# A change to a kernel

A Trainium2 kernel in Tile for eight cores. Each change is traced through the code before it is run; then its result is given, and at the end why.

## The inputs

From the reference program:

~~~python
D_MODEL = 1024
BATCH = 1
SEQ = 1024
DEPTH = 2
N_META = 16
GRID_W = 64
N_MIXERS = 3
RMS_EPS = 1e-6
NA_HEADS = 16
NA_HEAD_DIM = D_MODEL // NA_HEADS
WIN_H = 8
WIN_W = 16
COL_QBLOCK = WIN_W
COL_KBLOCK = 2 * WIN_W
GQA_Q_HEADS = 16
GQA_KV_HEADS = 4
GQA_HEAD_DIM = D_MODEL // GQA_Q_HEADS
Q_BLOCK = 128
ROPE_THETA = 10000.0
ML_HEADS = 4
ML_QK_DIM = D_MODEL // (2 * ML_HEADS)
ML_V_DIM = D_MODEL // ML_HEADS
ML_CHUNK = 64
FFN_RAW = -(-8 * D_MODEL // 3)
FFN_HIDDEN = -(-FFN_RAW // 256) * 256
kernel_name = 'hybrid_natten_gqa_mlstm_encoder'
_drawn_inputs = setup_float32
def setup_float32(seed: int = 0) -> dict:
    key = jax.random.key(0)
    ks = jax.random.split(key, 24)
    f32 = jnp.float32
    n_a = len(range(0, DEPTH, N_MIXERS))
    n_b = len(range(1, DEPTH, N_MIXERS))
    n_c = len(range(2, DEPTH, N_MIXERS))
    def w(k, shape, fan_in):
        return jax.random.normal(k, shape, f32) * (fan_in ** -0.5)
    def gain(k, shape):
        return 1.0 + 0.05 * jax.random.normal(k, shape, f32)
    gqa_cols = (GQA_Q_HEADS + 2 * GQA_KV_HEADS) * GQA_HEAD_DIM
    ml_cols = 2 * ML_HEADS * ML_QK_DIM + 2 * ML_HEADS * ML_V_DIM + 4 * ML_HEADS
    ib = 0.1 * jax.random.normal(ks[15], (n_c, 2, ML_HEADS), f32)
    fb = jnp.linspace(3.0, 6.0, ML_HEADS, dtype=f32) + 0.1 * jax.random.normal(ks[16], (n_c, 2, ML_HEADS), f32)
    c_gate_bias = jnp.stack([ib[:, 0], fb[:, 0], ib[:, 1], fb[:, 1]], axis=1)
    return {
        'x': jax.random.normal(ks[0], (BATCH, SEQ, D_MODEL), f32),
        'meta_tokens': jax.random.normal(ks[1], (N_META, D_MODEL), f32),
        'norm_mix': gain(ks[2], (DEPTH, D_MODEL)),
        'norm_ffn': gain(ks[3], (DEPTH, D_MODEL)),
        'norm_final': gain(ks[4], (D_MODEL,)),
        'a_w_qkv': w(ks[5], (n_a, D_MODEL, 3 * D_MODEL), D_MODEL),
        'a_rel_bias': 0.5 * jax.random.normal(ks[6], (n_a, NA_HEADS, 2 * WIN_H - 1, 2 * WIN_W - 1), f32),
        'a_meta_bias': 0.1 * jax.random.normal(ks[7], (n_a, NA_HEADS, N_META), f32),
        'a_w_o': w(ks[8], (n_a, D_MODEL, D_MODEL), D_MODEL),
        'b_w_qkv': w(ks[9], (n_b, D_MODEL, gqa_cols), D_MODEL),
        'b_q_norm': gain(ks[10], (n_b, GQA_HEAD_DIM)),
        'b_k_norm': gain(ks[11], (n_b, GQA_HEAD_DIM)),
        'b_w_o': w(ks[12], (n_b, D_MODEL, D_MODEL), D_MODEL),
        'c_w_in': w(ks[13], (n_c, D_MODEL, ml_cols), D_MODEL),
        'c_gate_bias': c_gate_bias,
        'c_out_norm': gain(ks[14], (n_c, ML_HEADS * ML_V_DIM)),
        'c_w_o': w(ks[17], (n_c, ML_HEADS * ML_V_DIM, D_MODEL), ML_HEADS * ML_V_DIM),
        'ffn_w1': w(ks[18], (DEPTH, D_MODEL, FFN_HIDDEN), D_MODEL),
        'ffn_w3': w(ks[19], (DEPTH, D_MODEL, FFN_HIDDEN), D_MODEL),
        'ffn_w2': w(ks[20], (DEPTH, FFN_HIDDEN, D_MODEL), FFN_HIDDEN),
    }
def setup_float32(seed=0):
    import zlib
    import numpy as np
    out = dict(_drawn_inputs(seed))
    spreads = {}
    factors = {'norm_mix': 3.271, 'a_meta_bias': 8.0, 'b_q_norm': 8.0, 'b_k_norm': 8.0}
    for name, (base, spread) in spreads.items():
        noise = np.random.default_rng([zlib.crc32(name.encode()), seed]).standard_normal(out[name].shape)
        drawn = base * np.exp(spread * noise) if base else spread * noise
        out[name] = __import__('jax').numpy.asarray(drawn.astype(out[name].dtype))
    for name, factor in factors.items():
        out[name] = (out[name] * factor).astype(out[name].dtype)
    return out
def setup_inputs():
    return {k: jnp.asarray(v).astype(jnp.bfloat16) for k, v in setup_float32(0).items()}
~~~

## The kernel

This version passes the check below. Parts that the changes do not touch are left out, as marked.

~~~python
import numpy as np
import ml_dtypes
import concourse.bass as bass
from concourse import mybir
from concourse.masks import make_identity
ALL = ("core_a", "core_b", "hbm")
BF, FH, F32 = mybir.dt.bfloat16, mybir.dt.float16, mybir.dt.float32
ACTF = mybir.ActivationFunctionType
ALU = mybir.AluOpType
AX = mybir.AxisListType
GROUPS = [list(range(8))]
EPS = 1e-6
NP = (64, 66)
KS = (0, 8, 24, 32)
HALF_R0 = (0, 4)
HALF_NR = (11, 12)
HT = (128, 128, 96)
NEG = -1e30
def input_shard_spec():
    return {
        "meta_tokens": (ALL, None),
        "a_rel_bias": (None, ALL, None, None),
        "a_meta_bias": (None, ALL, None),
        "ffn_w1": (None, None, ALL),
        "ffn_w3": (None, None, ALL),
    }
# ... lines 27 to 57 left out
def kernel(tc, ins, outs):
# ... lines 59 to 62 left out
    tpad_dram = nc.dram_tensor("tpad", [2, 23, 63], BF)
    SYNC = mybir.DependencyInfo(mybir.DependencyClass.Sync, mybir.DependencyReason.DATA)
    NOSYNC = mybir.DependencyInfo(mybir.DependencyClass.NoSync, mybir.DependencyReason.DATA)
    ET = mybir.EngineType
    def after(later, earlier, info=SYNC):
        tc.add_manual_dep(later.ins, earlier.ins.name, info, reason="kernel order")
# ... lines 69 to 74 left out
    ):
        def written_order():
            cm = tc.manual_schedule(engines={ET.PE, ET.Activation, ET.DVE, ET.Pool, ET.SP})
            cm.__enter__()
            return cm
# ... lines 80 to 82 left out
        def mm(dtype=F32, n=512):
            return pmm.tile([128, n], dtype, name="mm", tag="mm")
        def sa_(dtype=F32, n=512):
            return ps1.tile([128, n], dtype, name="s1", tag="s1")
        def sb_(dtype=F32, n=512):
            return ps2.tile([128, n], dtype, name="s2", tag="s2")
        turn, single = [0], [False]
        def acc():
            if single[0]:
                return sa_()
            turn[0] ^= 1
            return mm() if turn[0] else sa_()
        boot = per.tile([128, 8, 1024], BF, name="boot", tag="wo")
# ... lines 96 to 99 left out
        gn = nat.tile([40, 128], BF, name="gn")
# ... lines 101 to 104 left out
        tpad = nat.tile([46, 63], BF, name="tpad_sb")
# ... lines 106 to 108 left out
        wa = nat.tile([128, 8, 3, 128], BF, name="wa", tag="wa")
        wsrc = ins["a_w_qkv"][0].rearrange("(k p) (s c) -> p k s c", p=128, s=3)
        def load_wa(s):
            return nc.sync.dma_start(out=wa[:, :, s, :], in_=wsrc[:, :, s, bass.ds(pid * 128, 128)])
        load_wa(2)
        load_wa(1)
        mbb = nat.tile([128, 2, 16], BF, name="mbb")
# ... lines 116 to 118 left out
        idf = per.tile([128, 128], F32, name="idf")
        make_identity(nc, idf[:])
        idb = per.tile([128, 128], BF, name="idb")
        nc.vector.tensor_copy(idb[:], idf[:])
        idh = per.tile([128, 128], FH, name="idh")
        nc.vector.tensor_copy(idh[:], idf[:])
        onesd = per.tile([128, 128], BF, name="onesd")
        nc.gpsimd.memset(onesd[:], 1.0 / 1024.0)
        epst = per.tile([128, 1], F32, name="epst")
        nc.gpsimd.memset(epst[:], EPS)
        qz = nat.tile([128, 2, 1040], FH, name="qz")
        nc.vector.memset(qz[64:128, 0, :], 0.0)
        nc.vector.memset(qz[0:64, 1, :], 0.0)
        hT = [per.tile([128, 8, n], F32, name=f"hT{p}") for p, n in enumerate(NP)]
        gT = per.tile([128, 40], F32, name="gT")
        xps = []
        for p in range(2):
            ps = pmm.tile([128, 512], BF, name="xps", tag="mm")
# ... lines 137 to 139 left out
        mps = ps1.tile([128, 64], BF, name="mps", tag="s1")
# ... lines 141 to 150 left out
        def vol(shape, size, name):
            t = wk.tile([128, size], FH, name=name, bufs=1)
            n = int(np.prod(shape))
            dims = " ".join("abc"[:len(shape)])
            return t[:, 0:n].rearrange(f"p ({dims}) -> p {dims}", **dict(zip("abc", shape)))
        class Norm:
            def __init__(self, p, gcol, n=None):
                self.p, self.n, self.gcol = p, n or NP[p], gcol
                self.sq = wk.tile([128, 8, NP[p]], BF, name=f"sq{p}", bufs=1)[:, :, 0:self.n]
                self.hg = wk.tile([128, 8, NP[p]], F32, name=f"hg{p}", bufs=1)[:, :, 0:self.n]
            def squares(self, g):
                ks = slice(4 * g, 4 * g + 4)
                nc.scalar.activation(self.sq[:, ks, :], hT[self.p][:, ks, 0:self.n], ACTF.Square)
                gv = gT[:, self.gcol + 4 * g:self.gcol + 4 * g + 4].unsqueeze(2).to_broadcast([128, 4, self.n])
                nc.gpsimd.tensor_tensor(self.hg[:, ks, :], hT[self.p][:, ks, 0:self.n], gv, op=ALU.mult)
            def rstd(self):
                n = self.n
                ss = mm()
                for k in range(8):
                    nc.tensor.matmul(ss[:, 0:n], lhsT=onesd[:], rhs=self.sq[:, k, :], start=k == 0, stop=k == 7)
                lg = wk.tile([128, NP[self.p]], F32, name=f"lg{self.p}", bufs=1)[:, 0:n]
                nc.scalar.activation(lg, ss[:, 0:n], ACTF.Ln, bias=epst[:])
                nc.scalar.activation(ss[:, 128:128 + n], lg, ACTF.Exp, scale=-0.5)
                self.rs = ss[:, 128:128 + n]
            def result(self):
                u = vol([8, self.n], 8 * NP[self.p], f"u{self.p}")
                self.last = nc.vector.tensor_tensor(u, self.hg, self.rs.unsqueeze(1).to_broadcast([128, 8, self.n]), op=ALU.mult)
                return u
        class FinalNorm(Norm):
            def __init__(self, p, gcol, n):
                super().__init__(p, gcol, n)
                self.hgb = vol([8, n], 8 * NP[p], f"u{p}").bitcast(BF)
            def squares(self, g):
                ks = slice(4 * g, 4 * g + 4)
                nc.scalar.activation(self.sq[:, ks, :], hT[self.p][:, ks, 0:self.n], ACTF.Square)
                gv = gT[:, self.gcol + 4 * g:self.gcol + 4 * g + 4].unsqueeze(2).to_broadcast([128, 4, self.n])
                nc.gpsimd.tensor_tensor(self.hgb[:, ks, :], hT[self.p][:, ks, 0:self.n], gv, op=ALU.mult)
            def rstd(self):
                ss = mm()
                for k in range(8):
                    nc.tensor.matmul(ss[0:64, 0:1], lhsT=self.sq[:, k, :], rhs=onesd[:, 0:1], start=k == 0, stop=k == 7)
                lg = wk.tile([64, 2], F32, name=f"lgt{self.p}", bufs=1)
                nc.scalar.activation(lg[:, 0:1], ss[0:64, 0:1], ACTF.Ln, bias=epst[0:64])
                nc.scalar.activation(lg[:, 1:2], lg[:, 0:1], ACTF.Exp, scale=-0.5)
                self.rt = lg[:, 1:2]
        def warm(tile_of, reps, cols=512):
            ps = tile_of()
            rhs = idb[:].unsqueeze(1).to_broadcast([128, cols // 128, 128])
            for _ in range(reps):
                nc.tensor.matmul(ps[:, 0:cols], lhsT=idb[:], rhs=rhs, start=True, stop=True)
        def new_uall():
            return per.tile([128, 2, 8, 8, 66], FH, name="uall", tag="uall")
        def send_u(cc, sem, uall, p, u):
            dst = uall[:, p, :, :, 0:u.shape[2]]
            inc = cc.remote_dma_broadcast_einops(dst, u, remote_sem=sem, repeat="R p k t -> S p R k t")
            cc.wait_inc(sem, inc, acquire=[dst])
        def send_heads(cc, sem, ain, ao):
            inc = cc.remote_dma_broadcast_einops(ain, ao, remote_sem=sem, rearrange="R p S t -> S p R t")
            cc.wait_inc(sem, inc, acquire=[ain])
        def project(uall, lhs, m, p, rh, n=None):
            n = n or NP[p]
            ps = acc()
            for k in range(8):
                nc.tensor.matmul(ps[0:m, 0:4 * n], lhsT=lhs(k), rhs=uall[:, p, 4 * rh:4 * rh + 4, k, 0:n],
                                 start=k == 0, stop=k == 7)
            return ps[0:m, 0:4 * n].rearrange("d (r t) -> d r t", t=n)
        def residual(norm, g, terms):
            p, n = norm.p, norm.n
            ps = acc()
            for m in range(4):
                tl = terms(4 * g + m)
                for i, (l, r) in enumerate(tl):
                    nc.tensor.matmul(ps[:, n * m:n * m + n], lhsT=l, rhs=r, start=i == 0, stop=i == len(tl) - 1)
                yield
            hv = hT[p][:, 4 * g:4 * g + 4, 0:n]
            nc.vector.tensor_tensor(hv, ps[:, 0:4 * n].rearrange("p (m t) -> p m t", t=n), hv, op=ALU.add)
            norm.squares(g)
        def run(gen):
            for _ in gen:
                pass
        def out_terms(w, ain):
            return lambda m: [(w[:, k, 128 * m:128 * m + 128], ain[:, k, :]) for k in range(8)]
        def down_terms(w2, ga):
            return lambda m: [(w2[0:HT[t], t, r, 128 * m:128 * m + 128], ga[0:HT[t], t, r, :]) for t in range(3) for r in range(8)]
        class Ffn:
            def __init__(self, uall, w13, sizes):
                self.uall, self.w13, self.sizes = uall, w13, sizes
                self.gt, self.ga = ([vol([3, 8, n], 24 * NP[p], f"{g}{p}") for p, n in enumerate(sizes)] for g in ("gt", "ga"))
            def group(self, p, t, rh):
                n = self.sizes[p]
                a = project(self.uall, lambda k: self.w13[:, k, 128 * t:128 * t + 128], 128, p, rh, n)
                b = project(self.uall, lambda k: self.w13[:, k, 448 + 128 * t:576 + 128 * t], 128, p, rh, n)
                s = wk.tile([128, 4, 66], F32, name="silu", bufs=2)
                e = nc.scalar.activation(s[:, :, 0:n], a, ACTF.Silu)
                nc.vector.tensor_tensor(self.gt[p][:, t, 4 * rh:4 * rh + 4, :], b, s[:, :, 0:n], op=ALU.mult)
                return e
            def last(self, p):
                n = self.sizes[p]
                gt = self.gt[p][:, 2]
                small = acc()
                for k in range(8):
                    for rh in range(2):
                        nc.tensor.matmul(small[64 * rh:64 * rh + 64, 0:4 * n], lhsT=self.w13[:, k, 256:320],
                                         rhs=self.uall[:, p, 4 * rh:4 * rh + 4, k, 0:n], start=k == 0, stop=k == 7)
                s = wk.tile([128, 4, 66], F32, name="silu", bufs=2)
                nc.scalar.activation(s[:, :, 0:n], small[:, 0:4 * n].rearrange("d (r t) -> d r t", t=n), ACTF.Silu)
                for rh in range(2):
                    o = 64 * rh
                    nc.vector.tensor_tensor(gt[64:96, 4 * rh:4 * rh + 4, :], small[o + 32:o + 64, 0:4 * n].rearrange("d (r t) -> d r t", t=n),
                                            s[o:o + 32, :, 0:n], op=ALU.mult)
                for rh in range(2):
                    ps = project(self.uall, lambda k: self.w13[:, k, 320:448], 128, p, rh, n)
                    s = wk.tile([128, 4, 66], F32, name="silu", bufs=2)
                    e = nc.scalar.activation(s[64:128, :, 0:n], ps[64:128], ACTF.Silu)
                    nc.vector.tensor_tensor(gt[0:64, 4 * rh:4 * rh + 4, :], ps[0:64], s[64:128, :, 0:n], op=ALU.mult)
                return e
            def send(self, cc, sem, p, part):
                sl, mp = ((slice(0, 2), 128), (slice(2, 3), 96))[part]
                ga, gt = self.ga[p][0:mp, sl], self.gt[p][0:mp, sl]
                inc = cc.remote_dma_broadcast_einops(ga, gt, remote_sem=sem, rearrange="R p a S t -> S p a R t")
                cc.wait_inc(sem, inc, acquire=[ga])
        def ffn_rest(f, first, load=None):
            groups = [(p, t, rh) for p in range(2) for t, rh in ((0, 0), (0, 1), (1, 0), (1, 1), (2, 1))][first:]
            with tc.collective(replica_groups=GROUPS, shared_outs=f.ga, sems=4) as cc:
                for p, t, rh in groups:
                    e = f.group(p, t, rh) if t < 2 else f.last(p)
                    if load:
                        load(e)
                    if t >= 1 and rh == 1:
                        f.send(cc, cc.sems[2 * p + t - 1], p, t - 1)
            nc.scalar.preload_act_table_set("natural_log_exp_and_others")
        def finish_mixer(cc, uall, up, norm, wo, ain1):
            f = Ffn(uall, up, (NP[0], norm.n))
            f.group(0, 0, 0)
            f.group(0, 0, 1)
            for g in range(2):
                run(residual(norm, g, out_terms(wo, ain1)))
            f.group(0, 1, 0)
            nc.scalar.preload_act_table_set("natural_log_exp_and_others")
            norm.rstd()
            send_u(cc, cc.sems[3], uall, 1, norm.result())
            return f
        def down(f, w2, gcol, between, behind, kind=Norm):
            n0, n1 = (kind(p, gcol, f.sizes[p]) for p in range(2))
            t0, t1 = down_terms(w2, f.ga[0]), down_terms(w2, f.ga[1])
            run(residual(n0, 0, t0))
            run(residual(n0, 1, t0))
            r = residual(n1, 0, t1)
            next(r)
            n0.rstd()
            between(0, n0)
            run(r)
            run(residual(n1, 1, t1))
            n1.rstd()
            between(1, n1)
            behind()
        def gated(gate, out, in_):
            d = nc.sync.dma_start(out=out, in_=in_)
            if gate is not None:
                after(d, gate)
            return d
        def up_loads(i):
            w = per.tile([128, 8, 704], BF, name=f"w13_{i}", tag="w13")
            w1, w3 = (ins[name][i].rearrange("(k p) f -> p k f", p=128) for name in ("ffn_w1", "ffn_w3"))
            parts = ((0, w1, 0, 288), (448, w3, 0, 256), (288, w3, 256, 96), (384, w1, 288, 64))
            return w, [(w[:, :, o:o + m], src[:, :, c:c + m]) for o, src, c, m in parts]
        def wo_loads(name, src):
            w = per.tile([128, 8, 1024], BF, name=name, tag="wo")
            sv = src[0].rearrange("(k p) f -> p k f", p=128)
            return w, [(w[:, k:k + 4], sv[:, k:k + 4]) for k in range(0, 8, 4)]
        def down_loads(i):
            w2 = per.tile([128, 3, 8, 1024], BF, name=f"w2_{i}", tag="w2")
            src = ins["ffn_w2"][i].rearrange("(r z) f -> z r f", z=352)
            return w2, ([(w2[:, t, r:r + 4], src[128 * t:128 * t + 128, r:r + 4]) for t in range(2) for r in (0, 4)]
                        + [(w2[0:64, 2], src[288:352]), (w2[64:96, 2], src[256:288])])
        uall = new_uall()
        tflip = nat.tile([46, 63], BF, name="tflip")
        nc.gpsimd.tensor_scalar(tflip[:], tpad[:, ::-1], -1.0, 0.0, op0=ALU.mult, op1=ALU.add)
        nc.sync.dma_start(out=tpad_dram[:, :, :].rearrange("h r c -> (h r) c"), in_=tflip[:])
        with tc.collective(replica_groups=GROUPS, shared_outs=[uall[:]], sems=2) as cc:
            norms = [Norm(p, 0) for p in range(2)]
            for p in range(2):
                for g in range(2):
                    norms[p].squares(g)
                if p == 0:
                    norms[0].rstd()
            norms[1].rstd()
            warm(sb_, 9)
            for p in range(2):
                u = norms[p].result()
                send_u(cc, cc.sems[p], uall, p, u)
        vch = [nat.tile([128, 4, n, 2, 128], FH, name=f"vch{n}") for n in (3, 4)]
        for t in vch:
            for h in range(2):
                nc.vector.memset(t[:, :, :, h, 64 * (1 - h):64 * (1 - h) + 64], 0.0)
        after(load_wa(0), norms[0].last)
        mexp = nat.tile([128, 2, 993], BF, name="mexp")
        td = tpad_dram[:, :, :]
        for a in range(8):
            src = bass.AP(td.tensor, (7 - a) * 63, [[1, 16], [1449, 2], [1, 993]])
            nc.sync.dma_start(out=mexp[16 * a:16 * a + 16, :, :], in_=src)
        msk = nat.tile([128, 3, 736], BF, name="msk")
        nc.sync.dma_start(out=msk[:], in_=mask_dram[:, :, :])
        nmb = nat.tile([128, 2, 16], BF, name="nmb")
        nc.gpsimd.tensor_scalar(nmb[:], mbb[:], -1.0, 0.0, op0=ALU.mult, op1=ALU.add)
        bia = nat.tile([128, 2, 4, 768], BF, name="bia")
        def bias_tile(eng, half, j, h):
            mv = mexp[:, h, :]
            v = (0, 1, 1, 2)[j]
            x0 = (16, 8, 8, 0)[j]
            nr = HALF_NR[half]
            i0 = 4 if half == 0 else 0
            off = 368 * half
            src = bass.AP(mv.tensor, mv.offset + i0 * 63 + 47 - x0, [mv.ap[0], [-8, 4], [63, nr], [-1, 8]])
            dst = bia[:, h, j, off:off + nr * 32].rearrange("p (g a b) -> p g a b", g=4, b=8)
            mk = msk[:, v, 352 * half:352 * half + nr * 32].rearrange("p (g a b) -> p g a b", g=4, b=8)
            eng.tensor_tensor(dst, src, mk, op=ALU.add)
        for half in range(2):
            for h in range(2):
                o = (352, 752)[half]
                nc.gpsimd.tensor_copy(bia[:, h, :, o:o + 16], nmb[:, h:h + 1, :].to_broadcast([128, 4, 16]))
        for half in range(2):
            for j in range(4):
                for h in range(2):
                    if half:
                        bias_tile(nc.gpsimd, half, j, h)
        kT = nat.tile([128, 1040], FH, name="kT")
        vT = [nat.tile([128, 8, nr, 8], FH, name=f"vT{i}") for i, nr in enumerate(HALF_NR)]
        vTm = nat.tile([128, 16], FH, name="vTm")
        dve_bias = [(0, j, h) for j in range(4) for h in range(2)]
        got0 = None
        for p in range(2):
            for s in (2, 1, 0):
                for rh in range(2):
                    ps = project(uall, lambda k: wa[:, k, s, :], 128, p, rh)
                    c0, m0 = 512 * p + 256 * rh, 1024 + 8 * rh
                    if s == 1:
                        nc.vector.tensor_copy(kT[:, c0:c0 + 256].rearrange("d (r c) -> d r c", c=64), ps[:, :, 0:64])
                        if p == 1:
                            nc.vector.tensor_copy(kT[:, m0:m0 + 8].rearrange("d (r c) -> d r c", c=2), ps[:, :, 64:66])
                    elif s == 0:
                        for h in range(2):
                            d = slice(64 * h, 64 * h + 64)
                            qv = qz[d, h, 512 * p:512 * p + 512].rearrange("d (j r c) -> d r j c", j=4, c=16)[:, 4 * rh:4 * rh + 4]
                            sv = ps[d, :, 0:64].rearrange("d r (j c) -> d r j c", c=16)
                            if h == 0:
                                nc.scalar.mul(qv, sv, -0.125)
                            else:
                                nc.vector.tensor_scalar(qv, sv, -0.125, None, op0=ALU.mult)
                            if p == 1:
                                nc.scalar.mul(qz[d, h, m0:m0 + 8].rearrange("d (r c) -> d r c", c=2), ps[d, :, 64:66], -0.125)
                    else:
                        for half in range(2):
                            rows = [(q, 8 * p + 4 * rh + q - HALF_R0[half]) for q in range(4)]
                            rows = [(q, i) for q, i in rows if 0 <= i < HALF_NR[half]]
                            if not rows:
                                continue
                            q0, i0, cnt = rows[0][0], rows[0][1], len(rows)
                            dv = vT[half][:, :, i0:i0 + cnt, :].rearrange("d g r c -> d r g c")
                            sv = ps[:, q0:q0 + cnt, 0:64].rearrange("d r (g c) -> d r g c", c=8)
                            cp = (nc.scalar.copy if half == 0 else nc.vector.tensor_copy)(dv, sv)
                            if p == 1 and rh == 0 and half == 0:
                                got0 = cp
                        if p == 1:
                            for _ in range(4):
                                bias_tile(nc.vector, *dve_bias.pop(0))
                            nc.scalar.copy(vTm[:, 8 * rh:8 * rh + 8].rearrange("d (r c) -> d r c", c=2), ps[:, :, 64:66])
        wo0, loads = wo_loads("wo_0", ins["a_w_o"])
        up0, l2 = up_loads(0)
        for o, i in loads + l2:
            gated(got0, o, i)
        w2, w2_loads = down_loads(0)
        chunks = (((0, 128), (128, 256), (256, 352)), ((0, 96), (96, 192), (192, 288), (288, 384)))
        def v_chunks(half, jj):
            vf = vT[half][:].rearrange("d g r c -> d (g r c)")
            vps = sb_(FH, 1024)
            nch = len(chunks[half])
            for j in (jj, jj + 1):
                base = KS[j] // 8 * HALF_NR[half] * 8
                for c, (c0, c1) in enumerate(chunks[half]):
                    o = (nch * (j - jj) + c) * 128
                    nc.tensor.transpose(vps[0:c1 - c0, o:o + 128], vf[:, base + c0:base + c1], idh[:])
                nc.tensor.transpose(vps[96:112, o:o + 128], vTm[:], idh[:])
            vv = vps[:, 0:256 * nch].rearrange("p (j c h d) -> p j c h d", c=nch, h=2, d=64)
            dst = vch[half][:, jj:jj + 2].rearrange("p j c h (a d) -> p j c (h a) d", d=64)[:, :, :, 0:4:3, :]
            rows = chunks[half][0][1]
            for j in range(2):
                nc.vector.tensor_copy(dst[0:rows, j, 0:nch - 1], vv[0:rows, j, 0:nch - 1])
                nc.scalar.copy(dst[0:112, j, nch - 1], vv[0:112, j, nch - 1])
        kgrid = kT[:, 0:1024].rearrange("d (r g c) -> d g r c", g=8, c=8)
        def new_ao(p, n=None):
            return vol([8, n or NP[p]], 8 * NP[p], f"ao{p}")
        def new_ain(p, n=None):
            return vol([8, n or NP[p]], 8 * NP[p], f"ain{p}")
        ao = [new_ao(p) for p in range(2)]
        ain = [new_ain(p) for p in range(2)]
        tiles = [(0, j, h) for j in range(4) for h in range(2)] + [(1, j, h) for j in range(4) for h in range(2)]
        tiles.insert(9, (2, 0, 0))
        tiles.insert(12, (2, 0, 1))
        flipped = nat.tile([128, 5, 4, 128], FH, name="flipped", tag="wa")
        turned = []
        ops, pts, mxs_, psbs, zs = {}, {}, {}, {}, {}
        def t_scores(i):
            half, j, h = tiles[i]
            ps = sa_()
            if half == 2:
                nc.tensor.matmul(ps[0:16, 0:16], lhsT=qz[:, h, 1024:1040], rhs=kT[:, 1024:1040], start=True, stop=True)
                np_, n, bias = 16, 16, nmb[0:16, h, :]
            else:
                nr, r0 = HALF_NR[half], HALF_R0[half]
                np_, n = 128, nr * 32 + 16
                lq = qz[:, h, 512 * half + 128 * j:512 * half + 128 * j + 128]
                nc.tensor.matmul(ps[:, 0:nr * 32], lhsT=lq, rhs=kgrid[:, KS[j] // 8:KS[j] // 8 + 4, r0:r0 + nr, :], start=True, stop=True)
                nc.tensor.matmul(ps[:, nr * 32:n], lhsT=lq, rhs=kT[:, 1024:1040], start=True, stop=True)
                bias = bia[:, h, j, 368 * half:368 * half + n]
            z = nat.tile([128, 400], F32, name="z", bufs=3)
            mx = nat.tile([128, 4], F32, name="mx", bufs=6)
            pt = nat.tile([128, 400], FH, name="pt", bufs=5)
            nc.vector.tensor_tensor_reduce(z[0:np_, 0:n], ps[0:np_, 0:n], bias, 1.0, 3.0e38, ALU.add, ALU.min, mx[0:np_, 0:1])
            pts[i], mxs_[i], zs[i] = (pt, np_, n), mx, z
        def t_exp(i):
            pt, np_, n = pts[i]
            mx = mxs_[i]
            return nc.scalar.activation(pt[0:np_, 0:n], zs.pop(i)[0:np_, 0:n], ACTF.Exp, bias=mx[0:np_, 0:1], scale=-1.0, accum_out=mx[0:np_, 2:3])
        def t_scale(i):
            pt, np_, n = pts[i]
            mx = mxs_.pop(i)
            nc.vector.reciprocal(mx[0:np_, 3:4], mx[0:np_, 2:3])
            nc.gpsimd.tensor_scalar(pt[0:np_, 0:n], pt[0:np_, 0:n], mx[0:np_, 3:4], 0.0, op0=ALU.mult, op1=ALU.add)
        def key_chunks(half):
            return {0: ((0, 128), (128, 256), (256, 368)), 1: ((0, 96), (96, 192), (192, 288), (288, 400)), 2: ((0, 16),)}[half]
        def t_flip(i):
            half, j, h = tiles[i]
            pt, np_, n = pts.pop(i)
            pc = key_chunks(half)
            pps = sb_(FH, 1024)
            psb = flipped[:, len(turned) % 5]
            turned.append(i)
            psbs[i] = psb
            if half == 2:
                nc.tensor.transpose(pps[96:112, 0:16], pt[0:16, 0:16], idh[0:16, 0:16])
                nc.vector.tensor_copy(psb[96:112, 0, 0:16], pps[96:112, 0:16])
                return
            for c, (c0, c1) in enumerate(pc):
                nc.tensor.transpose(pps[0:c1 - c0, 128 * c:128 * c + np_], pt[0:np_, c0:c1], idh[0:np_, 0:np_])
            lastn = pc[-1][1] - pc[-1][0]
            nf = len(pc) - 1
            rows = pc[0][1]
            nc.vector.tensor_copy(psb[0:rows, 0:nf, :].rearrange("p a b -> p (a b)"), pps[0:rows, 0:128 * nf])
            nc.scalar.copy(psb[0:lastn, nf, :], pps[0:lastn, 128 * nf:128 * nf + 128])
        def t_values(i):
            half, j, h = tiles[i]
            d = slice(64 * h, 64 * h + 64)
            psb = psbs.pop(i)
            if h == 0:
                ops[half, j] = mm()
            op = ops[half, j]
            pc = key_chunks(half)
            nq = 16 if half == 2 else 128
            for c, (c0, c1) in enumerate(pc):
                kr = slice(96, 112) if half == 2 else slice(0, c1 - c0)
                lv = vch[0][kr, 0, 2, h] if half == 2 else vch[half][kr, j, c, h]
                nc.tensor.matmul(op[:, 0:nq], lhsT=lv, rhs=psb[kr, c, 0:nq], start=h == 0 and c == 0, stop=h == 1 and c == len(pc) - 1)
            if h == 1:
                if half == 2:
                    nc.scalar.copy(ao[1][:, :, 64:66], op[:, 0:16].rearrange("p (s t) -> p s t", t=2))
                else:
                    nc.scalar.copy(ao[half][:, :, 16 * j:16 * j + 16], op[:, 0:128].rearrange("p (s c) -> p s c", c=16))
        uall = new_uall()
        wb = per.tile([128, 8, 256], BF, name="wb")
        bsrc = ins["b_w_qkv"][0].rearrange("(k p) c -> p k c", p=128)
        kvh = pid // 2
        qkn = per.tile([2, 64], BF, name="qkn")
        w2_loads += [
            (wb[:, :, 0:128], bsrc[:, :, bass.ds(pid * 128, 128)]),
            (wb[:, :, 128:192], bsrc[:, :, bass.ds(kvh * 64 + 1024, 64)]),
            (wb[:, :, 192:256], bsrc[:, :, bass.ds(kvh * 64 + 1280, 64)]),
            (qkn[0:1, :], ins["b_q_norm"][:, :]),
            (qkn[1:2, :], ins["b_k_norm"][:, :]),
        ]
        def ffn_load(e, k=2):
            for _ in range(k):
                if w2_loads:
                    o, s_ = w2_loads.pop(0)
                    gated(e, o, s_)
        with tc.collective(replica_groups=GROUPS, shared_outs=[ain[0], ain[1], uall[:]], sems=4) as cc:
            nm = [Norm(p, 16) for p in range(2)]
            T = len(tiles)
            for i in range(T + 5):
                if i < T:
                    t_scores(i)
                    warm(mm, 1, 256)
                if 2 <= i < T + 2:
                    t_scale(i - 2)
                if 0 <= i - 4 < T:
                    t_flip(i - 4)
                if i < T:
                    e = t_exp(i)
                    if i in (0, 2, 13):
                        gated(e, *w2_loads.pop(0))
                if i in (0, 2, 6, 8):
                    v_chunks(i // 6, i % 6)
                if i >= 5:
                    t_values(i - 5)
                if i == 12:
                    send_heads(cc, cc.sems[0], ain[0], ao[0])
                if i in (15, 16):
                    run(residual(nm[0], i - 15, out_terms(wo0, ain[0])))
                if i == 17:
                    nm[0].rstd()
                if i == 18:
                    send_u(cc, cc.sems[1], uall, 0, nm[0].result())
                if i >= T:
                    warm(sa_, 1)
            send_heads(cc, cc.sems[2], ain[1], ao[1])
            f = finish_mixer(cc, uall, up0, nm[1], wo0, ain[1])
        nat_cm.__exit__(None, None, None)
        gqa_cm = tc.sbuf_pool(name="gqa", bufs=1, reuse_waits="tile")
        gq_ = gqa_cm.__enter__()
        rope = gq_.tile([128, 2, 1040], F32, name="rope")
        w2_loads.append((rope[0:64], rope_dram[:, :, :]))
        ffn_rest(f, 3, ffn_load)
        assert not w2_loads
        wo1, loads = wo_loads("wo_1", ins["b_w_o"])
        up1, l2 = up_loads(1)
        late = loads + l2
        blk = gq_.tile([128, 128], BF, name="blk")
        nc.gpsimd.memset(blk[:], 0.0)
        nc.gpsimd.memset(blk[0:64, 0:64], 1.0 / 64.0)
        nc.gpsimd.memset(blk[64:128, 64:128], 1.0 / 64.0)
        qa = gq_.tile([128, 2048], FH, name="qa")
        ka = gq_.tile([128, 1040], FH, name="ka")
        nc.gpsimd.memset(qa[64:128, :], 0.0)
        nc.gpsimd.memset(ka[64:128, :], 1.0)
        vaug = gq_.tile([128, 9, 128], FH, name="vaug")
        nc.gpsimd.memset(vaug[:, :, 64:128], 1.0)
        vT2 = gq_.tile([128, 1040], FH, name="vT2")
        qkT = sb_(BF, 512)
        nc.tensor.transpose(qkT[0:64, 0:2], qkn[0:2, :], idb[0:2, 0:2])
        gq = per.tile([128, 2], F32, name="gq")
        for half in range(2):
            d = slice(64 * half, 64 * half + 64)
            nc.vector.tensor_scalar(gq[d, 0:1], qkT[0:64, 0:1], 0.125, None, op0=ALU.mult)
            nc.vector.tensor_copy(gq[d, 1:2], qkT[0:64, 1:2])
        perm = gq_.tile([128, 128], FH, name="perm")
        pv, iv = (t[:].rearrange("p (g s c) -> p g s c", s=2, c=16) for t in (perm, idh))
        for b in range(2):
            nc.vector.tensor_copy(pv[:, :, b, :], iv[:, :, 1 - b, :])
        ropek = gq_.tile([64, 2, 1040], F32, name="ropek")
        for i in range(2):
            nc.scalar.mul(ropek[:, i, :], rope[0:64, i, :], gq[0:64, 1:2])
            nc.vector.tensor_scalar(rope[64:128, i, :], rope[0:64, i, :], gq[0:64, 0:1], None, op0=ALU.mult)
        for i in range(2):
            nc.scalar.mul(rope[0:64, i, :], rope[0:64, i, :], gq[0:64, 0:1])
        class Unit:
            def __init__(self, q, p, rh):
                self.q, self.p, self.rh, self.n = q, p, rh, NP[p]
                self.m = 128 if q else 64
                self.c0, self.w = 512 * p + 4 * rh * NP[p], 4 * NP[p]
            def project(self, uall, products=True):
                n, m, w = self.n, self.m, self.w
                cols = slice(0, 128) if self.q else slice(128, 256)
                self.ps = project(uall, lambda k: wb[:, k, cols], 128, self.p, self.rh).rearrange("d r t -> d (r t)")
                self.sq = wk.tile([128, 264], BF, name="rsq", bufs=2)
                self.gate = nc.scalar.activation(self.sq[0:m, 0:w], self.ps[0:m], ACTF.Square)
                tab = (rope if self.q else ropek)[0:m, :, self.c0:self.c0 + w]
                self.tab = tab
                if products:
                    self.products()
            def products(self):
                m, w = self.m, self.w
                self.ab = gq_.tile([128, 2, 264], FH, name="rab", bufs=3)
                nc.vector.tensor_tensor(self.ab[0:m, :, 0:w], self.ps[0:m].unsqueeze(1).to_broadcast([m, 2, w]), self.tab, op=ALU.mult)
            def turn(self):
                m, w = self.m, self.w
                ss = acc() if single[0] else sb_()
                nc.tensor.matmul(ss[0:m, 0:w], lhsT=blk[0:m, 0:m], rhs=self.sq[0:m, 0:w], start=True, stop=True)
                rl = gq_.tile([128, 264], F32, name="rrl", bufs=1)
                nc.scalar.activation(rl[0:m, 0:w], ss[0:m, 0:w], ACTF.Ln, bias=epst[0:m])
                self.rs = gq_.tile([128, 264], F32, name="rrs", bufs=2)
                nc.scalar.activation(self.rs[0:m, 0:w], rl[0:m, 0:w], ACTF.Exp, scale=-0.5)
                if not self.q:
                    nc.scalar.copy(vT2[64:128, self.c0:self.c0 + w], self.ps[64:128])
                self.rot = acc()
                nc.tensor.matmul(self.rot[0:m, 0:w], lhsT=idh[0:m, 0:m], rhs=self.ab[0:m, 0, 0:w], start=True, stop=False)
                nc.tensor.matmul(self.rot[0:m, 0:w], lhsT=perm[0:m, 0:m], rhs=self.ab[0:m, 1, 0:w], start=False, stop=True)
            def place(self):
                n, w = self.n, self.w
                if not self.q:
                    nc.vector.tensor_tensor(ka[0:64, self.c0:self.c0 + w], self.rot[0:64, 0:w], self.rs[0:64, 0:w], op=ALU.mult)
                    return
                rv, sv = (t[:, 0:w].rearrange("d (r t) -> d r t", t=n) for t in (self.rot, self.rs))
                for h in range(2):
                    d = slice(64 * h, 64 * h + 64)
                    g0 = 1024 * h + 512 * self.p + 256 * self.rh
                    nc.vector.tensor_tensor(qa[0:64, g0:g0 + 256].rearrange("d (r c) -> d r c", c=64), rv[d, :, 0:64], sv[d, :, 0:64], op=ALU.mult)
        units = [Unit(q, p, rh) for p in range(2) for q in (False, True) for rh in range(2)]
        uall = new_uall()
        with tc.collective(replica_groups=GROUPS, shared_outs=[uall[:]], sems=2) as cc:
            def hand(p, norm):
                send_u(cc, cc.sems[p], uall, p, norm.result())
            def first_units():
                units[0].project(uall)
            down(f, w2, 8, hand, first_units)
        w2, w2_loads = down_loads(1)
        ao = [new_ao(p, 64) for p in range(2)]
        ain = [new_ain(p, 64) for p in range(2)]
        mxs = gq_.tile([128, 16, 4], F32, name="mxs")
        hl = gq_.tile([128, 16, 2], FH, name="hl")
        live = {}
        CHUNKS = {"A": (0, 256), "B": (256, 256), "C": (1024, 512), "D": (512, 512), "E": (1536, 512)}
        def scores(qt, b):
            s1 = sa_()
            nc.tensor.matmul(s1[:], lhsT=qa[:, 128 * qt:128 * qt + 128], rhs=ka[:, 512 * b:512 * b + 512], start=True, stop=True)
            return s1
        def half_max(qt, b):
            s1 = scores(qt, b)
            nc.vector.tensor_reduce(mxs[:, qt, b:b + 1], s1[:], axis=AX.X, op=ALU.max)
        def max_of(c):
            q0, w = CHUNKS[c]
            t0, nq = q0 // 128, w // 128
            live[c, "mr"] = sm = mm()
            for i in range(nq):
                nc.tensor.matmul(sm[:, 16 * i:16 * i + 16], lhsT=qa[:, 128 * (t0 + i):128 * (t0 + i) + 128], rhs=ka[:, 1024:1040], start=True, stop=True)
            qs = slice(t0, t0 + nq)
            nc.vector.tensor_reduce(mxs[:, qs, 2], sm[:, 0:16 * nq].rearrange("p (a b) -> p a b", b=16), axis=AX.X, op=ALU.max)
            nc.vector.tensor_reduce(mxs[:, qs, 3], mxs[:, qs, 0:3], axis=AX.X, op=ALU.max)
            nc.vector.tensor_copy(hl[:, qs, 0], mxs[:, qs, 3])
            nc.vector.tensor_tensor(hl[:, qs, 1], mxs[:, qs, 3], hl[:, qs, 0], op=ALU.subtract)
        def rows_of(c):
            q0, w = CHUNKS[c]
            mr = live.pop((c, "mr"))
            for i in range(w // 128):
                nc.tensor.matmul(mr[64:66, 128 * i:128 * i + 128], lhsT=hl[:, q0 // 128 + i, :], rhs=idh[:], start=True, stop=True)
            nc.scalar.mul(qa[64:66, q0:q0 + w], mr[64:66, 0:w], -1.0)
        def invert(c):
            q0, w = CHUNKS[c]
            op = live[c, "op"]
            rd = live[c, "rd"] = gq_.tile([64, 512], F32, name="rd")
            nc.scalar.activation(rd[:, 0:w], op[64:128, 0:w], ACTF.Ln)
            nc.scalar.activation(rd[:, 0:w], rd[:, 0:w], ACTF.Exp, scale=-1.0)
        def invert_part(c, i):
            live[c, "rd"] = live.get((c, "rd")) or gq_.tile([64, 512], F32, name="rd")
            nc.vector.reciprocal(live[c, "rd"][:, 128 * i:128 * i + 128], live[c, "op"][64:128, 128 * i:128 * i + 128])
        def divide(c):
            q0, w = CHUNKS[c]
            op, rd = live[c, "op"], live[c, "rd"]
            h, p, s0 = q0 // 1024, q0 % 1024 // 512, q0 % 512 // 64
            nc.vector.tensor_tensor(ao[p][64 * h:64 * h + 64, s0:s0 + w // 64, 0:64], op[0:64, 0:w].rearrange("p (s t) -> p s t", t=64),
                                    rd[:, 0:w].rearrange("p (s t) -> p s t", t=64), op=ALU.mult)
        def weigh(c, kt):
            q0, w = CHUNKS[c]
            kn = 128 if kt < 8 else 16
            if kt == 0:
                live[c] = gq_.tile([128, 9, 512], FH, name="pT", bufs=2)
            s2 = sb_()
            nc.tensor.matmul(s2[0:kn, 0:w], lhsT=ka[:, 128 * kt:128 * kt + kn], rhs=qa[:, q0:q0 + w], start=True, stop=True)
            return nc.scalar.activation(live[c][0:kn, kt, 0:w], s2[0:kn, 0:w], ACTF.Exp)
        def values(c, kt):
            q0, w = CHUNKS[c]
            kn = 128 if kt < 8 else 16
            if kt == 0:
                live[c, "op"] = mm()
            op = live[c, "op"]
            nc.tensor.matmul(op[:, 0:w], lhsT=vaug[0:kn, kt, :], rhs=live[c][0:kn, kt, 0:w], start=kt == 0, stop=kt == 8)
        queue = [(qt, b) for qt in (2, 3, 8, 9, 10, 11, 4, 5, 6, 7, 12, 13, 14, 15) for b in range(2)]
        def step():
            half_max(*queue.pop(0))
        units[1].project(uall)
        warm(acc, 1)
        units[0].turn()
        units[2].project(uall)
        units[1].turn()
        units[0].place()
        warm(acc, 1)
        units[3].project(uall)
        units[2].turn()
        units[1].place()
        units[4].project(uall)
        units[3].turn()
        units[2].place()
        units[5].project(uall)
        units[4].turn()
        half_max(0, 0)
        units[4].place()
        units[5].turn()
        half_max(1, 0)
        units[5].place()
        units[3].place()
        warm(mm, 2)
        vps = sb_(FH, 1024)
        for kt in range(9):
            kn = 128 if kt < 8 else 16
            nc.tensor.transpose(vps[0:kn, 64 * kt:64 * kt + 64], vT2[64:128, 128 * kt:128 * kt + kn], idh[64:128, 64:128])
        for o, s_ in late:
            gated(units[5].gate, o, s_)
        half_max(0, 1)
        half_max(1, 1)
        max_of("A")
        nc.scalar.copy(vaug[:, 0:8, 0:64], vps[:, 0:512].rearrange("p (g d) -> p g d", d=64))
        nc.scalar.copy(vaug[0:16, 8, 0:64], vps[0:16, 512:576])
        u6, u7 = units[6], units[7]
        single[0] = True
        u6.project(uall, False)
        rows_of("A")
        uall2 = new_uall()
        with tc.collective(replica_groups=GROUPS, shared_outs=[ain[0], ain[1], uall2[:]], sems=4) as cc:
            nm = [Norm(p, 24, 64) for p in range(2)]
            ot = out_terms(wo1, ain[0])
            names = "ABCDE"
            steps = [(c, kt) for c in names for kt in range(9)]
# ... lines 762 to 769 left out
            def pe(start, dur):
                clk["pe"] = max(clk["pe"], start) + dur
                return clk["pe"] + 0.2
            def on(eng, start, dur):
                clk[eng] = max(clk[eng], start) + dur
                return clk[eng] + 0.15
            def dve_due(until):
                while dve_wait and dve_wait[0][0] <= max(until, clk["dve"]):
                    t, fn, dur, then = dve_wait.pop(0)
                    fn()
                    end = on("dve", t, dur)
                    if then:
                        then(end)
            def later(lst, *item):
                lst.append(item)
                lst.sort(key=lambda x: x[0])
            def u_start(u, then):
                def turned(t):
                    def go():
                        u.turn()
                        e = pe(t, 0.4)
                        a = on("act", on("act", e, 0.36), 0.31)
                        later(dve_wait, a, u.place, 0.67, then)
                    later(pe_wait, t, go)
                t = on("act", clk["pe"] + 0.2, 0.27)
                later(dve_wait, clk["pe"] + 0.2, u.products, 0.62, lambda d: turned(max(d, t)))
            q_ready = {"D": 0.0, "E": 0.0}
            def u7_go():
                u7.project(uall, False)
                pe(max(banks["s1"][-3], 0.0), 1.1)
                banks["s1"].append(clk["pe"] + 0.9)
                u_start(u7, lambda t: q_ready.update(D=t, E=t))
            u_start(u6, None)
            q_ready.update(D=1e9, E=1e9)
            def rows_go(c):
                def go():
                    rows_of(c)
                    e = pe(0.0, 0.3)
                    ready[c] = on("act", e, 0.26 if c == "B" else 0.48)
                return go
            def wo_go(g):
                def go():
                    run(residual(nm[0], g, ot))
                    pe(max(banks["s1"][-3], 0.0), 1.1)
                    on("dve", clk["pe"] + 0.2, 0.34)
                    banks["s1"].append(clk["dve"])
                    a = on("act", clk["dve"] + 0.15, 0.34)
                    if g == 0:
                        later(pe_wait, clk["pe"], wo_go(1))
                    else:
                        later(pe_wait, a, rstd_go)
                return go
            def rstd_go():
                nm[0].rstd()
                e = on("act", on("act", pe(0.0, 0.3), 0.3), 0.3)
                later(dve_wait, e, lambda: send_u(cc, cc.sems[1], uall2, 0, nm[0].result()), 0.4, None)
            def divided(c):
                def then(t):
                    if c == "C":
                        send_heads(cc, cc.sems[0], ain[0], ao[0])
                        later(pe_wait, t + 2.5, wo_go(0))
                return then
# ... lines 832 to 890 left out
            single[0] = False
            send_heads(cc, cc.sems[2], ain[1], ao[1])
            f = finish_mixer(cc, uall2, up1, nm[1], wo1, ain[1])
        gqa_cm.__exit__(None, None, None)
        ffn_rest(f, 3, ffn_load)
        every = per.tile([64, 2, 2, 8, 512], BF, name="every", tag="uall")
        ov = outs[0][0].rearrange("(q r p) f -> q p r f", q=2, p=64)
        with tc.collective(replica_groups=GROUPS, shared_outs=[every[:]], sems=4) as cc:
            def final(p, norm):
                for c in range(2):
# ... lines 901 to 903 left out
                    ysb = wk.tile([64, 512], BF, name=f"ysb{c}", bufs=2)
# ... lines 905 to 917 left out
~~~

## The check

Each version is built for the chip and then run in the instruction-level simulator with its race detector on. The run must end, and the outputs must be finite and agree with the reference within bounds. A version can fail by a data race, a semaphore race, a deadlock, NaN or inf, wrong values, a read of memory that it has not written, or a refusal by the build. The simulator fills memory that was never written with NaN and refuses most reads of bytes that still belong to an earlier tile. Tile gives a tile its slot at its first write; tiles of one tag take their slots in the order in which the code first writes them, while other ready work may be reordered; a deadlock over slots is found when the kernel is built.

## Change 1, to the kernel above

~~~diff
--- before.py
+++ after.py
@@ -445,8 +445,8 @@
         ao = [new_ao(p) for p in range(2)]
         ain = [new_ain(p) for p in range(2)]
         tiles = [(0, j, h) for j in range(4) for h in range(2)] + [(1, j, h) for j in range(4) for h in range(2)]
-        tiles.insert(9, (2, 0, 0))
-        tiles.insert(12, (2, 0, 1))
+        tiles.insert(10, (2, 0, 0))
+        tiles.insert(11, (2, 0, 1))
         flipped = nat.tile([128, 5, 4, 128], FH, name="flipped", tag="wa")
         turned = []
         ops, pts, mxs_, psbs, zs = {}, {}, {}, {}, {}
@@ -554,11 +554,11 @@
                     t_values(i - 5)
                 if i == 12:
                     send_heads(cc, cc.sems[0], ain[0], ao[0])
-                if i in (15, 16):
-                    run(residual(nm[0], i - 15, out_terms(wo0, ain[0])))
+                if i in (14, 15):
+                    run(residual(nm[0], i - 14, out_terms(wo0, ain[0])))
+                if i == 16:
+                    nm[0].rstd()
                 if i == 17:
-                    nm[0].rstd()
-                if i == 18:
                     send_u(cc, cc.sems[1], uall, 0, nm[0].result())
                 if i >= T:
                     warm(sa_, 1)
~~~

### Trace

1. The hunks.
 - Hunk 1 changes where the two meta tiles enter `tiles`. It touches the order of `ops` accumulators (tag "mm"), the `flipped` sub-slots and the z/mx/pt rotation.
 - Hunk 2 moves the half-0 residual from i = 15, 16 to 14, 15, `nm[0].rstd()` from 17 to 16, and `send_u` on `cc.sems[1]` from 18 to 17. It touches `ain[0]`, hT[0], `ss` (tag "mm"), u0 and uall.

2. The list by hand. Before: 8=(1,0,0), 9=(2,0,0), 10=(1,0,1), 11=(1,1,0), 12=(2,0,1), 13=(1,1,1). After: 8=(1,0,0), 9=(1,0,1), 10=(2,0,0), 11=(2,0,1), 12=(1,1,0), 13=(1,1,1). The length stays 18, tiles 0 to 7 are unmoved, and every h=0 still precedes its h=1, so `ops[half, j] = mm()` exists before it is read.

3. Is `ao[0]` complete when sent at i=12? `t_values(i - 5)` at i=12 handles tile 7=(0,3,1), whose copy fills the last columns. It precedes `send_heads(cc, cc.sems[0], ain[0], ao[0])`. Unchanged.

4. Does the residual at i=14 read `ain[0]` too early? `cc.wait_inc(sem, inc, acquire=[ain])` is written at i=12, before the matmuls that read `ain[:, k, :]`, so the data dependency stands with one iteration less slack. Could PE stalled on it close a cycle between cores? Each core's send reads only what tiles 0 to 7 write, all ahead in every queue. The shorter distance costs time only.

5. "mm" slots; the pool depth is in left-out lines.
 Old peak: at i=15 `ops[1,0]` and `ops[2,0]` are open while the `warm(mm, 1, 256)` tile is taken, making three. At i=17 `ops[1,1]`, `ops[2,0]` and the warm tile again make three.
 New: at i=13 `ops[1,0]` opens. At i=14 a warm tile comes, then values(9) closes `ops[1,0]`, then the first residual takes its accumulator. At i=15 a warm tile, then `ops[2,0]` opens. At i=16 a warm tile, values(11) closes it, `ss` opens. At i=17 a warm tile, then values(12) opens `ops[1,1]` while `ss` waits for `result()`.
 Peak is at most three, and the warm tile has no reader beyond its own matmul. In the old order two accumulators stayed open across a warm allocation; now the one tile open across a warm is `ops` or `ss`.

6. Could `ops[1,1]` at i=17 wait for `ss` in a cycle? `ss` is released by the DVE multiply in `result()`, which needs hg, and the Exp into `ss[:, 128:128 + n]` from i=16. Neither needs values(12). No cycle.

7. acc() parity: twelve qkv projections leave `turn` at 0, so the residuals take mm then s1, as before. The number of acc calls is unchanged, and each residual is evacuated by its DVE add, which is written immediately after it.

8. `flipped[:, len(turned) % 5]`: tile 10 uses sub-slot 0, tile 11 sub-slot 1. Sub-slot 0 last belonged to tile 5, read by values(5) at i=10, and its flip is at i=14. The meta flip writes `psb[96:112, 0, 0:16]`, exactly what `kr = slice(96, 112)` reads. A later half-1 tile writes 96 rows for chunks 0 to 2 and 112 for chunk 3, exactly what values reads. No unwritten byte is reached.

9. Meta value operand: `vch[0][kr, 0, 2, h]` was filled by `v_chunks(0, 0)` at i=0. Both operands start at partition 96. The half-1 values start at i=13, after v_chunks(1, ·) at i=6 and 8. Covered.

10. z, mx, pt (3, 6, 5 buffers): lifetimes count iterations, not tile kinds. pt(i) is first written by t_exp(i), after t_flip(i-4); five suffice. Reads use `np_, n` of the same tile.

11. Accumulation flags: `start=h == 0 and c == 0` and `stop=h == 1 and ...` give one group per PSUM tile. The Trainium skill says a first_mm clears bits over its whole bank; a warm or residual between values(10) and values(11) lives in another tile, hence another bank. The sum survives.

12. Norm chain: squares(1) is written at i=15, rstd at i=16, result at i=17, in that order. `rs` stays in `ss` until read. Sends keep sems 0, 1, 2, 3. The Pool's t_scale(16) now follows send_u instead of preceding it; nothing in that send depends on it. `ao[1][:, :, 64:66]` is copied at i=16, well before `send_heads(cc, cc.sems[2], ...)`.

13. Weighing: no fault was found. The riskiest access is the residual's read of `ain[0]` at i=14, closed by `cc.wait_inc(sem, inc, acquire=[ain])`; next is the "mm" rotation around `ss`, whose peak does not exceed the old one. The forecast is a pass.

Verdict before the run: it passes the check (chance of passing: 92 in 100).

### Result

The version passed the check.

## Why change 1 passed

A near version deadlocked:

~~~text
concourse.bass_interp.DeadlockException: Deadlock detected!
Tile mm_924 (needed by I-925, InstMatmult from kernel.py::200) is waiting for a slot of tag 'mm' (without tag= or offset=, a tile's tag is its name) of pool 'pmm' (bufs=3); all of that tag's slots are held by mm_787, mm_900, mm_905.
If the tiles on a line above must be live at the same time, raise bufs= for their tag or give some of them another tag.
Core 0, ins I-929, InstMatmult from kernel.py::495 deadlocked waiting for instruction I-925, InstMatmult from kernel.py::200 to start in instruction I-929
[cut]
~~~

From that version to this one:

~~~diff
--- before.py
+++ after.py
@@ -446,6 +446,6 @@
         ain = [new_ain(p) for p in range(2)]
         tiles = [(0, j, h) for j in range(4) for h in range(2)] + [(1, j, h) for j in range(4) for h in range(2)]
-        tiles.insert(9, (2, 0, 0))
-        tiles.insert(12, (2, 0, 1))
+        tiles.insert(10, (2, 0, 0))
+        tiles.insert(11, (2, 0, 1))
         flipped = nat.tile([128, 5, 4, 128], FH, name="flipped", tag="wa")
         turned = []
~~~

The tightest place is tag "mm", which the message gives as `bufs=3`. With `tiles.insert(10, (2, 0, 0))` and `tiles.insert(11, (2, 0, 1))`, the meta pair is adjacent. `ops[2,0]` opens at i=15 and its last matmul is in `t_values(11)` at i=16, before `nm[0].rstd()` takes `ss`. At i=17 only `ss` is held when `warm(mm, 1, 256)` asks; `ops[1,1]` then makes three at most.

In the near version the inserts were 9 and 12. `ops[2,0]` opened at i=14 and closed only in `t_values(12)` at i=17. At i=16 `ops[1,1]` and `ss` joined it: three held, mm_787, mm_900 and mm_905; the four matmuls of `t_values(11)` account for the gap between the last two. The warm tile at i=17, mm_924, needs a fourth. `t_values(12)` is written after that warm, and so is `result()`, which frees `ss` and follows the `t_flip(13)` copy on DVE. I-929, at line 495 a `t_flip` transpose, waits behind I-925. The rule comes from the message: a tile gets its slot when one of its tag is free.

The earlier kernel also used 9 and 12, but took `ss` at i=17 after `t_values(12)`, and i=18 has no `warm(mm, 1, 256)`.

On a chip. No chip run of this version is shown, and a pass in the simulator leaves that open.

The trace in hindsight. The forecast was right. Step 5 decided it, by counting the "mm" tiles iteration by iteration, and its peak of three agrees with the `bufs=3` in the message; the depth itself stood in left-out lines, so the step rested on not exceeding the old peak. Step 6 closes the wait around `ss` but names only hg and the Exp; the DVE copy of `t_flip(13)`, written before `result()` at i=17, is also ahead of it. It needs the PE past the warm, which has its slot here. The pass settles the slot doubt, and the residual's early read of `ain[0]` for the simulator only.

To carry over. When a normalisation or another step that takes a tile of a small tag moves one iteration earlier, list the tiles of that tag still open at the next allocation, and check that those released only by code written after it are fewer than the tag's `bufs`.
